# Expert phase epilogue: a separate buffer for the last block's down-projection weights, and the order of the Scalar engine's output evacuation in the final step

A Trainium2 kernel in raw Bass, reviewed for correctness before it was run.

## The reference

~~~python
import math
import jax, jax.numpy as jnp
from jax import lax
import numpy as np
D_MODEL = 1024
BATCH = 1
SEQ = 512
DEPTH = 1
DEC_BATCH = 1
DEC_SEQ = 1024
PAST_LEN = 128
H_RET = 8
DK_RET = 64
DV_RET = 64
RET_CHUNK = 128
H_MLA = 4
MLA_Q_RANK = 256
MLA_KV_RANK = 128
MLA_NOPE = 128
MLA_ROPE = 64
MLA_V = 128
Q_BLOCK = 128
ROPE_BASE = 10000.0
D_MIX = H_RET * DV_RET + H_MLA * MLA_V
D_IN = 2 * H_RET * DK_RET + 2 * H_RET * DV_RET + MLA_Q_RANK + MLA_KV_RANK + MLA_ROPE
N_GROUPS = 4
EXPERTS_PER_GROUP = 8
N_EXPERTS = N_GROUPS * EXPERTS_PER_GROUP
TOP_K = 2
D_EXPERT = 512
MOE_BLOCK = 128
EPS = 1e-6
kernel_name = 'hymba_retnet_mla_hmoe_encoder'
def _rmsnorm(x, g):
    xf = x.astype(jnp.float32)
    y = xf * lax.rsqrt(jnp.mean(xf * xf, axis=-1, keepdims=True) + EPS)
    return (y * g.astype(jnp.float32)).astype(x.dtype)
def _rope_tables(seq, dim):
    inv = 1.0 / (ROPE_BASE ** (jnp.arange(0, dim, 2, dtype=jnp.float32) / dim))
    ang = jnp.arange(seq, dtype=jnp.float32)[:, None] * inv[None, :]
    return jnp.cos(ang), jnp.sin(ang)
def _apply_rope(x, cos, sin):
    half = x.shape[-1] // 2
    xf = x.astype(jnp.float32)
    x1, x2 = xf[..., :half], xf[..., half:]
    c = cos[None, :, None, :]
    s = sin[None, :, None, :]
    return jnp.concatenate([x1 * c - x2 * s, x2 * c + x1 * s], axis=-1).astype(x.dtype)
def _excl_scan(s_chunks, decay_c, reverse):
    def step(carry, s_n):
        return carry * decay_c[None, :, None, None] + s_n, carry
    _, out = lax.scan(step, jnp.zeros_like(s_chunks[0]), s_chunks, reverse=reverse)
    return out
def _retention_bidir(q, k, v, log_decay):
    B, S, H, dk = q.shape
    dv = v.shape[-1]
    C = RET_CHUNK
    N = S // C
    lg = -jnp.exp(log_decay.astype(jnp.float32))
    lf, lb = lg[0], lg[1]
    idx = jnp.arange(C, dtype=jnp.float32)
    diff = idx[:, None] - idx[None, :]
    d_f = jnp.where(diff >= 0, jnp.exp(lf[:, None, None] * jnp.maximum(diff, 0.0)), 0.0)
    d_b = jnp.where(diff < 0, jnp.exp(lb[:, None, None] * jnp.maximum(-diff, 0.0)), 0.0)
    dmat = d_f + d_b
    qc = q.reshape(B, N, C, H, dk)
    kc = k.reshape(B, N, C, H, dk)
    vc = v.reshape(B, N, C, H, dv)
    scores = jnp.einsum('bnihd,bnjhd->bnhij', qc, kc, preferred_element_type=jnp.float32) * dmat[None, None]
    intra = jnp.einsum('bnhij,bnjhe->bnihe', scores, vc.astype(jnp.float32))
    w_kf = jnp.exp(lf[None, :] * (C - 1 - idx)[:, None])
    w_kb = jnp.exp(lb[None, :] * idx[:, None])
    s_f = jnp.einsum('bnjhd,bnjhe->nbhde', kc * w_kf[None, None, :, :, None], vc.astype(jnp.float32))
    s_b = jnp.einsum('bnjhd,bnjhe->nbhde', kc * w_kb[None, None, :, :, None], vc.astype(jnp.float32))
    st_f = _excl_scan(s_f, jnp.exp(lf * C), reverse=False)
    st_b = _excl_scan(s_b, jnp.exp(lb * C), reverse=True)
    q_f = qc * jnp.exp(lf[None, :] * (idx + 1.0)[:, None])[None, None, :, :, None]
    q_b = qc * jnp.exp(lb[None, :] * (C - idx)[:, None])[None, None, :, :, None]
    inter = jnp.einsum('bnihd,nbhde->bnihe', q_f, st_f) + jnp.einsum('bnihd,nbhde->bnihe', q_b, st_b)
    return (intra + inter).reshape(B, S, H, dv)
def _mla_attention(qn, qr, kn, kr, v):
    B, S, H, dn = qn.shape
    dr = qr.shape[-1]
    dv = v.shape[-1]
    nq = S // Q_BLOCK
    scale = (dn + dr) ** -0.5
    qn_b = qn.reshape(B, nq, Q_BLOCK, H, dn).swapaxes(0, 1)
    qr_b = qr.reshape(B, nq, Q_BLOCK, H, dr).swapaxes(0, 1)
    def attend(args):
        qnb, qrb = args
        s = (jnp.einsum('bqhd,bkhd->bhqk', qnb, kn, preferred_element_type=jnp.float32)
             + jnp.einsum('bqhr,bkr->bhqk', qrb, kr, preferred_element_type=jnp.float32)) * scale
        p = jax.nn.softmax(s, axis=-1)
        return jnp.einsum('bhqk,bkhd->bqhd', p.astype(v.dtype), v)
    o = lax.map(attend, (qn_b, qr_b))
    return o.swapaxes(0, 1).reshape(B, S, H * dv)
def _hier_moe(h, w_rg, w_re, w_g, w_u, w_d):
    B, S, D = h.shape
    T = B * S
    xt = h.reshape(T, D)
    pg = jax.nn.softmax(jnp.einsum('td,dg->tg', xt, w_rg, preferred_element_type=jnp.float32), axis=-1)
    g_sel = jnp.argmax(pg, axis=-1)
    p_sel = jnp.take_along_axis(pg, g_sel[:, None], axis=1)
    le = jnp.einsum('td,de->te', xt, w_re, preferred_element_type=jnp.float32).reshape(T, N_GROUPS, EXPERTS_PER_GROUP)
    le_sel = jnp.take_along_axis(le, g_sel[:, None, None], axis=1)[:, 0]
    pe = jax.nn.softmax(le_sel, axis=-1)
    top_p, top_i = lax.top_k(pe, TOP_K)
    top_p = top_p / jnp.sum(top_p, axis=-1, keepdims=True)
    gate = p_sel * top_p
    eid = g_sel[:, None] * EXPERTS_PER_GROUP + top_i
    A = T * TOP_K
    flat_e = eid.reshape(A)
    flat_tok = jnp.repeat(jnp.arange(T, dtype=jnp.int32), TOP_K)
    flat_w = gate.reshape(A)
    order = jnp.argsort(flat_e)
    se = flat_e[order]
    counts = jnp.bincount(flat_e, length=N_EXPERTS)
    starts = jnp.cumsum(counts) - counts
    pcounts = (counts + MOE_BLOCK - 1) // MOE_BLOCK * MOE_BLOCK
    pends = jnp.cumsum(pcounts)
    pstarts = pends - pcounts
    dest = pstarts[se] + (jnp.arange(A, dtype=jnp.int32) - starts[se])
    P = (A + MOE_BLOCK - 1) // MOE_BLOCK * MOE_BLOCK + N_EXPERTS * MOE_BLOCK
    nb = P // MOE_BLOCK
    tok_sorted = flat_tok[order]
    x_pad = jnp.zeros((P, D), h.dtype).at[dest].set(xt[tok_sorted])
    blk_e = jnp.minimum(jnp.searchsorted(pends, jnp.arange(nb, dtype=pends.dtype) * MOE_BLOCK, side='right'), N_EXPERTS - 1)
    def expert_block(args):
        xb, e = args
        return (jax.nn.silu(xb @ w_g[e]) * (xb @ w_u[e])) @ w_d[e]
    y_pad = lax.map(expert_block, (x_pad.reshape(nb, MOE_BLOCK, D), blk_e)).reshape(P, D)
    contrib = (y_pad[dest] * flat_w[order][:, None]).astype(h.dtype)
    y = jnp.zeros((T, D), h.dtype).at[tok_sorted].add(contrib)
    return y.reshape(B, S, D)
def _layer(x, g_mix, w_in, ret_log_decay, ret_gn_g, mla_q_norm_g, w_q_up, mla_kv_norm_g, w_kv_up,
           w_out, g_ffn, w_router_group, w_router_expert, w_exp_gate, w_exp_up, w_exp_down):
    B, S, _ = x.shape
    h = _rmsnorm(x, g_mix)
    proj = jnp.einsum('bsd,de->bse', h, w_in)
    sizes = [H_RET * DK_RET, H_RET * DK_RET, H_RET * DV_RET, H_RET * DV_RET, MLA_Q_RANK, MLA_KV_RANK, MLA_ROPE]
    cuts = []
    acc = 0
    for sz in sizes[:-1]:
        acc += sz
        cuts.append(acc)
    rq, rk, rv, rg, cq, ckv, kr = jnp.split(proj, cuts, axis=-1)
    cos_r, sin_r = _rope_tables(S, DK_RET)
    q = _apply_rope(rq.reshape(B, S, H_RET, DK_RET), cos_r, sin_r)
    k = _apply_rope(rk.reshape(B, S, H_RET, DK_RET), cos_r, sin_r) * (DK_RET ** -0.5)
    v = rv.reshape(B, S, H_RET, DV_RET)
    ret = _retention_bidir(q, k, v, ret_log_decay)
    mu = jnp.mean(ret, axis=-1, keepdims=True)
    var = jnp.mean(jnp.square(ret - mu), axis=-1, keepdims=True)
    ret = ((ret - mu) * lax.rsqrt(var + EPS)).reshape(B, S, H_RET * DV_RET) * ret_gn_g.astype(jnp.float32)
    ret_out = (jax.nn.silu(rg.astype(jnp.float32)) * ret).astype(x.dtype)
    cos_m, sin_m = _rope_tables(S, MLA_ROPE)
    qh = jnp.einsum('bsr,re->bse', _rmsnorm(cq, mla_q_norm_g), w_q_up).reshape(B, S, H_MLA, MLA_NOPE + MLA_ROPE)
    qn = qh[..., :MLA_NOPE]
    qr = _apply_rope(qh[..., MLA_NOPE:], cos_m, sin_m)
    kvh = jnp.einsum('bsr,re->bse', _rmsnorm(ckv, mla_kv_norm_g), w_kv_up).reshape(B, S, H_MLA, MLA_NOPE + MLA_V)
    kn = kvh[..., :MLA_NOPE]
    vm = kvh[..., MLA_NOPE:]
    krr = _apply_rope(kr.reshape(B, S, 1, MLA_ROPE), cos_m, sin_m)[:, :, 0]
    mla_out = _mla_attention(qn, qr, kn, krr, vm)
    mix = jnp.concatenate([ret_out, mla_out], axis=-1)
    x = x + jnp.einsum('bse,ed->bsd', mix, w_out)
    x = x + _hier_moe(_rmsnorm(x, g_ffn), w_router_group, w_router_expert, w_exp_gate, w_exp_up, w_exp_down)
    return x
def setup_inputs(seed: int = 0) -> dict:
    key = jax.random.key(seed)
    ks = jax.random.split(key, 20)
    f32 = jnp.float32
    nrm = lambda k, shape, scale: jax.random.normal(k, shape, f32) * scale
    base_decay = -(5.0 + jnp.arange(H_RET, dtype=f32)) * math.log(2.0)
    return {
        'x_prompt': nrm(ks[0], (BATCH, SEQ, D_MODEL), 1.0),
        'x_sample': nrm(ks[1], (DEC_BATCH, DEC_SEQ, D_MODEL), 1.0),
        'g_mix': 1.0 + nrm(ks[2], (DEPTH, D_MODEL), 0.01),
        'w_in': nrm(ks[3], (DEPTH, D_MODEL, D_IN), D_MODEL ** -0.5),
        'ret_log_decay': base_decay[None, None, :] + nrm(ks[4], (DEPTH, 2, H_RET), 0.1),
        'ret_gn_g': 1.0 + nrm(ks[5], (DEPTH, H_RET * DV_RET), 0.01),
        'mla_q_norm_g': 1.0 + nrm(ks[6], (DEPTH, MLA_Q_RANK), 0.01),
        'w_q_up': nrm(ks[7], (DEPTH, MLA_Q_RANK, H_MLA * (MLA_NOPE + MLA_ROPE)), MLA_Q_RANK ** -0.5),
        'mla_kv_norm_g': 1.0 + nrm(ks[8], (DEPTH, MLA_KV_RANK), 0.01),
        'w_kv_up': nrm(ks[9], (DEPTH, MLA_KV_RANK, H_MLA * (MLA_NOPE + MLA_V)), MLA_KV_RANK ** -0.5),
        'w_out': nrm(ks[10], (DEPTH, D_MIX, D_MODEL), D_MIX ** -0.5),
        'g_ffn': 1.0 + nrm(ks[11], (DEPTH, D_MODEL), 0.01),
        'w_router_group': nrm(ks[12], (DEPTH, D_MODEL, N_GROUPS), D_MODEL ** -0.5),
        'w_router_expert': nrm(ks[13], (DEPTH, D_MODEL, N_EXPERTS), D_MODEL ** -0.5),
        'w_exp_gate': nrm(ks[14], (DEPTH, N_EXPERTS, D_MODEL, D_EXPERT), D_MODEL ** -0.5),
        'w_exp_up': nrm(ks[15], (DEPTH, N_EXPERTS, D_MODEL, D_EXPERT), D_MODEL ** -0.5),
        'w_exp_down': nrm(ks[16], (DEPTH, N_EXPERTS, D_EXPERT, D_MODEL), D_EXPERT ** -0.5),
        'g_final': 1.0 + nrm(ks[17], (D_MODEL,), 0.01),
    }
def reference(x_prompt, x_sample, g_mix, w_in, ret_log_decay, ret_gn_g, mla_q_norm_g, w_q_up,
              mla_kv_norm_g, w_kv_up, w_out, g_ffn, w_router_group, w_router_expert,
              w_exp_gate, w_exp_up, w_exp_down, g_final):
    def trunk(x):
        for l in range(DEPTH):
            x = _layer(x, g_mix[l], w_in[l], ret_log_decay[l], ret_gn_g[l], mla_q_norm_g[l], w_q_up[l],
                       mla_kv_norm_g[l], w_kv_up[l], w_out[l], g_ffn[l], w_router_group[l],
                       w_router_expert[l], w_exp_gate[l], w_exp_up[l], w_exp_down[l])
        return _rmsnorm(x, g_final)
    y_prompt = trunk(x_prompt)
    y_sample = trunk(x_sample)
    return (y_prompt, y_sample)
_drawn_inputs = setup_inputs
def setup_inputs(seed=0):
    import zlib
    import numpy as np
    out = dict(_drawn_inputs(seed))
    spreads = {}
    factors = {'g_mix': 3.03,
     'ret_gn_g': 5.763,
     'mla_q_norm_g': 8.0,
     'mla_kv_norm_g': 7.256,
     'g_ffn': 3.097,
     'g_final': 5.744}
    for name, (base, spread) in spreads.items():
        noise = np.random.default_rng([zlib.crc32(name.encode()), seed]).standard_normal(out[name].shape)
        drawn = base * np.exp(spread * noise) if base else spread * noise
        out[name] = __import__('jax').numpy.asarray(drawn.astype(out[name].dtype))
    for name, factor in factors.items():
        out[name] = (out[name] * factor).astype(out[name].dtype)
    return out
~~~

## The kernel before

This version passed the check below.

Parts that the change does not touch are left out, as marked.

~~~python
from contextlib import ExitStack
import numpy as np
import concourse.bass as bass
from concourse import mybir
F32 = mybir.dt.float32
F32R = mybir.dt.float32r
BF16 = mybir.dt.bfloat16
I32 = mybir.dt.int32
U32 = mybir.dt.uint32
ALU = mybir.AluOpType
ACT = mybir.ActivationFunctionType
AX = mybir.AxisListType
P = 128
D = 1024
KD = D // P
SEQS = ((0, 4), (4, 8))
TILES = 12
TOK = TILES * P
HR, DR = 8, 64
RW = HR * DR
HM, NOPE, ROPE, VD = 4, 128, 64, 128
QRANK, KVRANK = 256, 128
CW = QRANK + KVRANK + ROPE
D_IN = 4 * RW + CW
EPS = 1e-6
M_KT, M_V, M_CT = 0, 512, 1024
M_W = 1536
W_QN, W_KT, W_VT, W_QR, W_CAT = 0, 1024, 1536, 2048, 2560
# ... lines 29 to 64 left out
def phase_sem(nc, sems, name):
    sems.append(nc.alloc_semaphore(name))
    return sems[-1]
SPACE_WORDS = 36504
class Space:
    KEYS, WORK, Q_HI, Q_LO, VALUES = 0, 8192, 12288, 17920, 14336
    ST, PARTS, TABS, KV, TURNED_HI, TURNED_LO = 14336, 18944, 19968, 23040, 25088, 29184
    ROPE, IDENT, ABSORB, SMALL = 33280, 34816, 34944, 36480
# ... lines 73 to 82 left out
def phase_project(nc, block, sems, space, lat, x_all, x_turned_all, w_in, g_mix, g_q, g_kv, rope, ident_d, log_decay, gn_g, dist_d, index_d, span_d,
                  mid, mixT, w_cat):
    shared, absorb, ident = space.shared, space.absorb, space.ident
    with ExitStack() as ctx:
# ... lines 87 to 89 left out
        N = TILES
        NST = 6
        HW = DR // 2
# ... lines 93 to 138 left out
        V, K, Q, C, G = range(5)
        COLS = {Q: (0, RW), K: (RW, RW), V: (2 * RW, RW), G: (3 * RW, RW), C: (4 * RW, CW)}
        SLOT = {K: 2, V: 1, Q: 0, G: 2, C: 1}
# ... lines 142 to 145 left out
        s_const, s_tabs, s_eps = sem("const"), sem("tabs"), sem("eps")
        s_raw, s_raw2 = ([sem(f"{n}{i}") for i in range(NST)] for n in ("raw", "raw2_"))
        s_whi, s_wlo = sem("whi"), sem("wlo")
        s_row, s_x, s_hi, s_lo = sem("row"), sem("x"), sem("hi"), sem("lo")
# ... lines 150 to 169 left out
        for first, tiles in SEQS:
            for t in range(first, first + tiles):
                if t > first and not last_of(t):
                    scan_steps.append((t, slice(0, DR), t, t + 1))
                if last_of(t):
                    scan_steps += [(t, slice(DR, P), i + 1, i) for i in range(t - 2, first - 1, -1)]
        TAIL = sum(1 for step in scan_steps if step[0] == N - 1)
# ... lines 177 to 181 left out
        def _(sp):
# ... lines 183 to 191 left out
            def load_w(m):
                k, cols, _, _, raw = piece(m)
                if m >= NST:
                    sp.wait_ge(s_wlo, m - NST + 1)
                sp.dma_start(raw, w_v[:, k, cols]).then_inc(s_raw[m % NST], 16)
            def keep_kv(t):
                sp.wait_ge(s_ktev, t + 1)
# ... lines 199 to 244 left out
        def _(pool):
# ... lines 246 to 259 left out
            for m in range(2 * KD, 5 * KD):
                k, cols, _, _, raw = piece(m)
                pool.wait_ge(s_wlo, m - NST + 1)
                pool.dma_start(raw, w_v[:, k, cols]).then_inc(s_raw2[m % NST], 16)
            pool.wait_ge(s_tabs, 160)
            def gated(t):
# ... lines 266 to 437 left out
        def _(act):
# ... lines 439 to 445 left out
            def split_w(m):
                k, _, hi, _, raw = piece(m)
                if m < 2 * KD:
                    act.wait_ge(s_raw[m % NST], 16 * (m // NST + 1))
                else:
                    act.wait_ge(s_raw2[m % NST], 16 * ((m - 2 * KD) // NST + 1))
                if m // KD == C:
                    act.wait_ge(s_pv, N)
                if m // KD == G:
                    act.wait_ge(s_pk, N)
                nc.scalar.activation(hi, raw, ACT.Copy, scale=g_col[:, k:k + 1]).then_inc(s_whi, 1)
            def square(t):
                act.wait_ge(s_row, 16 * (t + 1))
# ... lines 459 to 478 left out
            def take_own(t):
                act.wait_ge(s_own, t + 1)
                if not last_of(t):
                    ins = nc.scalar.copy(st[t + 1][0:DR].rearrange("p h d -> p (h d)"), pS[0:DR, :])
                if not first_of(t):
                    ins = nc.scalar.copy(st[t - 1][DR:P].rearrange("p h d -> p (h d)"), pS[DR:P, :])
                ins.then_inc(s_ownev, 1)
# ... lines 486 to 604 left out
        def _(dve):
# ... lines 606 to 609 left out
            def split_w(m):
                k, _, hi, lo, raw = piece(m)
                dve.wait_ge(s_whi, m + 1)
                nc.vector.scalar_tensor_tensor(out=lo, in0=raw, scalar=g_col[:, k:k + 1], in1=hi.bitcast(F32),
                                               op0=ALU.mult, op1=ALU.subtract).then_inc(s_wlo, 1)
            def invert(t):
# ... lines 616 to 827 left out
OUT_HI = ((15, 18), (16, 19), (11, 3), (0, 1), (2, 4), (14, 17), (26, 27), (10, 30))
OUT_LO = ((21, 24), (22, 25), (13, 8), (5, 6), (7, 9), (20, 23), (29, 28), (12, 31))
# ... lines 830 to 832 left out
SCALE = float(NOPE + ROPE) ** -0.5
# ... lines 834 to 898 left out
def phase_latent(nc, block, sems, space, lat, ahead, x_all, w_out, mixT, turn_last, take_last, bank_of_turned, bank_of_outputs):
    with ExitStack() as ctx:
# ... lines 901 to 940 left out
        NG_ = len(groups)
        units = [(s, h, b, j) for s, h, b in groups for j in range(4)]
        NU = len(units)
# ... lines 944 to 1024 left out
        def _(pe):
# ... lines 1026 to 1143 left out
            def weigh(g, part):
                s, h, b = groups[g]
                at = slot(g, 0)
                first, tiles = SEQS[s]
                pe.wait_ge(s_plo, done[4 * g + 4])
# ... lines 1149 to 1153 left out
                for k in range(4 * part, 4 * part + 4):
                    ins = three_passes(pe, po[:], v_hi[:, first + k, :], v_lo[:, first + k, :],
                                       pT3_hi[:, at + k, :], pT3_lo[:, at + k, :], k == 0, k == tiles - 1)
                ins.then_inc(s_o, 1)
            def weigh_last(pair):
# ... lines 1159 to 1231 left out
        def _(act):
# ... lines 1233 to 1275 left out
            def expo(u):
                S = SEQS[units[u][0]][1] * P
# ... lines 1278 to 1285 left out
            def take_hi(u, part):
                g, j = u // 4, u % 4
                for i, c in list(enumerate(banks(u)))[part]:
                    act.wait_ge(s_pt, done[u] + i + 1)
                    if slot_read(g):
                        act.wait_ge(s_o, slot_read(g) - (1 if g > HM and i == 0 else 0))
                    at = slot(g, i)
                    nc.scalar.copy(pT3_hi[:, at:at + 4, j * P:(j + 1) * P],
                                   pt[:, c * 512:(c + 1) * 512].rearrange("p (k i) -> p k i", k=4)
                                   ).then_inc(s_phi, 1)
# ... lines 1296 to 1380 left out
        def _(dve):
# ... lines 1382 to 1431 left out
            def peak(u):
                S = SEQS[units[u][0]][1] * P
# ... lines 1434 to 1436 left out
            def normalize(u):
                S = SEQS[units[u][0]][1] * P
# ... lines 1439 to 1446 left out
            def take_lo(u):
# ... lines 1448 to 1450 left out
                for i, c in enumerate(banks(u)):
                    if i:
                        between(u)
                    dve.wait_ge(s_phi, done[u] + i + 1)
                    at = slot(u // 4, i)
                    nc.vector.tensor_tensor(pT3_lo[:, at:at + 4, j * P:(j + 1) * P],
                                            pt[:, c * 512:(c + 1) * 512].rearrange("p (k i) -> p k i", k=4),
                                            pT3_hi[:, at:at + 4, j * P:(j + 1) * P].bitcast(F32),
                                            ALU.subtract).then_inc(s_plo, 1)
            def between(u):
# ... lines 1461 to 1515 left out
NE, NG, EPG = 32, 4, 8
FE = 512
ROWS = TILES * P
MORE = 2 * ROWS // (P + 1)
AHEAD = 5
EARLY = 3
NBLK = NE + MORE + AHEAD
NEVER = 1.0e30
NOWHERE = 1 << 20
def raw_span(j):
    return slice(2048 * (j % 2), 2048 * (j % 2 + 1))
KB = 1024
SHARED_WORDS, SPLIT_WORDS, PLAIN_WORDS = 16384, 11264, 25536
class Map:
    def __init__(self, arena, start):
        self.arena, self.next = arena, start
    def at(self, shape, dt, offset):
        count = 1
        for n in shape[1:]:
            count *= n
        words = count * (2 if dt == BF16 else 4) // 4
        view = self.arena[0:shape[0], offset // 4:offset // 4 + words]
        if dt not in (F32, F32R):
            view = view.bitcast(dt)
        if len(shape) == 3:
            return view.rearrange("p (a b) -> p a b", a=shape[1])
        if len(shape) == 4:
            return view.rearrange("p (a b c) -> p a b c", a=shape[1], b=shape[2])
        return view
    def add(self, shape, dt=F32):
        count = 1
        for n in shape[1:]:
            count *= n
        offset = self.next
        self.next += (count * (2 if dt == BF16 else 4) + 31) // 32 * 32
        return self.at(shape, dt, offset)
class Experts:
    def __init__(self, shared, split, plain, even_lo, odd_gate, odd_rest, x_late, sem):
        self.x_late = x_late
        halves = Map(split, 32 * KB)
        self.w_hi = [shared[:, m * 4096:(m + 1) * 4096] for m in range(3)]
        self.w_lo = [[even_lo[:, m * 4096:(m + 1) * 4096] for m in range(3)],
                     [shared[:, 12288:16384], split[:, 0:4096], split[:, 4096:8192]]]
        self.xT_hi, self.xT_lo = halves.add([P, D], F32R), halves.add([P, D], F32R)
        self.hT_hi, self.hT_lo = halves.add([P, FE], F32R), halves.add([P, FE], F32R)
        place = Map(plain, 84 * KB)
        self.raw = [[place.at([P, 4096], F32, 16 * m * KB) for m in range(3)],
                    [odd_gate, odd_rest[:, 0:4096], odd_rest[:, 4096:8192]]]
        self.y_sb = [place.at([P, D], F32, (48 + 4 * i) * KB) for i in range(2)]
        self.xg = [place.at([P, D], F32, (56 + 4 * i) * KB) for i in range(2)]
        self.act_g, self.h_sb = place.at([P, FE], F32, 80 * KB), place.at([P, FE], F32, 82 * KB)
        sb = place.add
        self.ident = sb([P, P])
        self.g_row, self.eps = sb([P, D]), sb([P, 1])
        self.lists = sb([P, NE, 2], I32)
        self.late, self.mid = ([sb([P, 2], I32) for _ in range(2)] for _ in range(2))
        self.code = [sb([P, 1], I32) for _ in range(2)]
        self.gate = [sb([P, 1]) for _ in range(2)]
        self.ssq, self.root, self.rstd = (sb([P, TILES + 3]) for _ in range(3))
        self.spare = sb([P, 1], I32)
        self.blocks = sb([1, 2, NBLK], I32)
        self.n_pairs = sb([1, 2], I32)
        self.first = sb([P, 1], I32)
        self.end = place.next
        self.s_raw = [[sem(f"raw{half}_{m}") for m in range(3)] for half in range(2)]
        self.s_whi = [sem(f"whi{m}") for m in range(3)]
        self.s_wlo = [sem(f"wlo{m}") for m in range(3)]
        self.s_gate, self.s_up, self.s_y = sem("gate"), sem("up"), sem("y")
        self.s_pairs, self.s_first = sem("pairs"), sem("first")
    def used(self, m):
        return (self.s_gate, self.s_up, self.s_y)[m]
    def load(self, sp, w_exp, e, m, half):
        sp.dma_start(self.raw[half][m][:, 0:4096], w_exp[m][e]).then_inc(self.s_raw[half][m], 16)
    def upper(self, eng, m, r, half):
        eng.wait_ge(self.s_raw[half][m], 16 * (r + 1))
        eng.wait_ge(self.used(m), 2 * r + half)
        eng.copy(self.w_hi[m], self.raw[half][m][:, 0:4096]).then_inc(self.s_whi[m], 1)
    def lower(self, eng, m, r, half):
        eng.wait_ge(self.s_whi[m], 2 * r + half + 1)
        eng.tensor_tensor(self.w_lo[half][m], self.raw[half][m][:, 0:4096], self.w_hi[m].bitcast(F32),
                          ALU.subtract).then_inc(self.s_wlo[m], 1)
def phase_mix(nc, block, sems, shared, split, plain, acc, ex, ahead, mixT, x_all, g_ffn, w_rg, w_re, ident_d, route_d, blocks_d, x_mid,
              h_rows, table, s_tick, s_tock, w_exp):
    with ExitStack() as ctx:
        def sem(name):
            return phase_sem(nc, sems, "d_" + name)
        halves, place = Map(split, 0), Map(plain, ex.end)
        sb = place.add
        blocks, n_pairs = ex.blocks, ex.n_pairs
        mT_hi, mT_lo = halves.at([P, 2, D], F32R, 0), halves.at([P, 2, D], F32R, 8 * KB)
        x2, h_sb = place.at([P, 2, D], F32, 48 * KB), place.at([P, 2, D], F32, 56 * KB)
        mx_places, xr_places = place.at([P, 2, D], F32, 64 * KB), place.at([P, 2, D], F32, 72 * KB)
        def mx(t, half):
            return ahead.mx[1] if isinstance(t, int) and t == 1 else mx_places[:, half, :]
        def xr(t, half):
            return ahead.xr if isinstance(t, int) and t == 0 else xr_places[:, half, :]
        hT = place.at([P, D], F32, 80 * KB)
        empty = place.at([P, NE * ROWS // P * 2], I32, 56 * KB)
        upto = place.at([P, MORE + AHEAD, NE], F32, 64 * KB)
        uses = place.at([P, MORE + AHEAD, NE], F32, 68 * KB)
        ident, g_row = ex.ident, ex.g_row
        route = sb([P, 2 * NE + 2 * P])
# ... lines 1618 to 1654 left out
        def _(sp):
# ... lines 1656 to 1662 left out
            for t in range(TILES):
# ... lines 1664 to 1673 left out
                if t in (3, 5, 7):
                    ex.load(sp, w_exp, 0, (t - 3) // 2, 0)
                elif t == 9:
                    ex.load(sp, w_exp, 1, 2, 1)
            sp.wait_ge(s_po, TILES)
            for m in range(2):
                ex.load(sp, w_exp, 1, m, 1)
        @block.gpsimd
        def _(pool):
# ... lines 1683 to 1699 left out
            def tile(r, half, last):
# ... lines 1701 to 1706 left out
                pool.dma_start(h_rows[t], h_sb[:, half, :]).then_inc(s_keep[half], 16)
                if not (isinstance(t, int) and t == 0):
                    enter(t - 1, 1 - half)
            def enter(t, half):
# ... lines 1711 to 1730 left out
        def _(pe):
            def project(t, half, b, ks):
                if b == 0 and 0 in ks:
                    pe.wait_ge(s_mlo, t + 1)
                    pe.wait_ge(s_x2, t - 1 if not isinstance(t, int) else max(0, t - 1))
                for k in ks:
                    rows = slice(k * P, (k + 1) * P)
# ... lines 1738 to 1755 left out
            def tile(r, half, last):
                t = 2 * r + half
                if not last:
                    project(t + 1, 1 - half, 0, range(KD))
                if not (isinstance(t, int) and t == 0):
                    place_in_queue(t - 1)
                pe.wait_ge(s_x2, t + 1)
                pe.wait_ge(s_htev, 2 * t)
                for b in range(2):
# ... lines 1765 to 1767 left out
                    ins.then_inc(s_ht, 1)
                if not last:
                    project(t + 1, 1 - half, 1, range(KD // 2))
                pe.wait_ge(s_htev, 2 * t + 2)
# ... lines 1772 to 1779 left out
                ins.then_inc(s_r, 1)
                if not last:
                    project(t + 1, 1 - half, 1, range(KD // 2, KD))
                if not (isinstance(t, int) and t == 0):
                    match_places(t - 1)
            pairs(pe, TILES, tile)
# ... lines 1786 to 1791 left out
        def _(act):
            def split(t, r, half):
                act.wait_ge(s_in[half], 16 * (r + 1))
                act.wait_ge(s_po, t - 1 if not isinstance(t, int) else max(0, t - 1))
                nc.scalar.copy(mT_hi[:, half, :], mx(t, half)).then_inc(s_mhi, 1)
            split(1, 0, 1)
# ... lines 1798 to 1803 left out
            def tile(r, half, last):
# ... lines 1805 to 1811 left out
                nc.scalar.activation(root[:], ssq[:], ACT.Sqrt, bias=eps[:], scale=1.0 / D).then_inc(s_root, 1)
                if not (isinstance(r, int) and r == TILES // 2 - 1):
                    split(t + 2, r + 1, half)
                if not last:
                    take_turned(t)
                act.wait_ge(s_odds, t + 1)
# ... lines 1818 to 1823 left out
        def _(dve):
# ... lines 1825 to 1874 left out
            def tile(r, half, last):
# ... lines 1876 to 1883 left out
                else:
                    nc.vector.tensor_tensor(x2[:, half, :], po[half], xr(t, half), ALU.add).then_inc(s_x2, 1)
                if not (isinstance(t, int) and t == 0):
                    queue(t - 1, 1 - half, not (isinstance(t, int) and t == 1))
                dve.wait_ge(s_root, t + 1)
                nc.vector.reciprocal(rstd[:], root[:]).then_inc(s_rstd, 1)
                dve.wait_ge(s_rstd, t + 1)
                nc.vector.scalar_tensor_tensor(out=h_sb[:, half, :], in0=x2[:, half, :], scalar=rstd[:, 0:1],
                                               in1=g_row[:], op0=ALU.mult, op1=ALU.mult).then_inc(s_h, 1)
                if not (isinstance(r, int) and r == TILES // 2 - 1):
                    split(t + 2, half)
                dve.wait_ge(s_r, t + 1)
# ... lines 1896 to 1935 left out
            tail.chain(nc.vector.tensor_scalar(who[:], who[:], float(NE - 1), None, ALU.min))
            tail.chain(nc.vector.tensor_tensor(base[:], step_no[:], gone[:], ALU.subtract))
            tail.chain(nc.vector.tensor_scalar(base[:], base[:], 1.0, float(P), ALU.add, ALU.mult))
            nc.vector.tensor_copy(blocks[:, 0, NE:], who[0:1, :])
            nc.vector.tensor_scalar(blocks[:, 1, NE:], base[0:1, :], float(ROWS - P), None, ALU.min)
            tail.chain(nc.vector.tensor_scalar(many_i[:, 0:1], incl[:, NE - 1:NE], float(NE + 1), None, ALU.add))
            tail.chain(nc.vector.tensor_scalar(many_i[:, 0:1], many_i[:, 0:1], 1, None, ALU.logical_shift_right))
            nc.vector.tensor_copy(n_pairs[:, 0:1], many_i[0:1, 0:1])
            nc.vector.tensor_scalar(n_pairs[:, 1:2], many_i[0:1, 0:1], float(-NE // 2), None, ALU.add).then_inc(ex.s_pairs, 1)
        return s_h, count_blocks, enter_last, entered
def phase_experts(nc, block, sems, split, plain, acc, ex, w_exp, h_rows, table, s_tick, x_mid, g_final, out, s_normed, count_blocks,
                  enter_last, entered):
    KF = FE // P
    with ExitStack() as ctx:
        def sem(name):
            return phase_sem(nc, sems, "e_" + name)
        ident, w_hi, w_lo, raw = ex.ident, ex.w_hi, ex.w_lo, ex.raw
        lists, late, mid, code, xg, y_sb, gate = ex.lists, ex.late, ex.mid, ex.code, ex.xg, ex.y_sb, ex.gate
        xT_hi, xT_lo, act_g, h_sb = ex.xT_hi, ex.xT_lo, ex.act_g, ex.h_sb
        hT_hi, hT_lo, g_row, eps = ex.hT_hi, ex.hT_lo, ex.g_row, ex.eps
        ssq, root, rstd = ex.ssq, ex.root, ex.rstd
        blocks, n_pairs = ex.blocks, ex.n_pairs
        x_place = [raw[0][1], raw[0][0], ex.x_late]
        x_sum = [x_place[t // 4][:, (t % 4) * D:(t % 4 + 1) * D] for t in range(TILES)]
        py, px = acc[:, 0:1024], acc[:, 2048:3072]
        pg, pu, ph = acc[:, 1024:1536], acc[:, 1536:2048], acc[:, 3072:3584]
        s_const = sem("const")
        s_raw, s_whi, s_wlo = ex.s_raw, ex.s_whi, ex.s_wlo
        s_xt, s_xhi, s_xlo = sem("xt"), sem("xhi"), sem("xlo")
        s_lists, s_copied, s_coded = sem("lists"), sem("copied"), sem("coded")
        s_late, s_xg, s_store = ([sem(f"{n}{i}") for i in range(2)] for n in ("late", "xg", "store"))
        s_gate, s_up, s_y = ex.s_gate, ex.s_up, ex.s_y
        s_silu, s_h, s_ht, s_hhi, s_hlo = (sem(n) for n in ("silu", "h", "ht", "hhi", "hlo"))
        s_ya, s_yd = sem("ya"), sem("yd")
        s_eps = sem("eps")
        s_xmid = [sem(f"xmid{j}") for j in range(6)]
        s_sq, s_root, s_rstd, s_out, s_kept = (sem(n) for n in ("sq", "root", "rstd", "out", "kept"))
        s_diag, s_across, s_both, s_twice, s_index = (sem(n) for n in ("diag", "across", "both", "twice", "index"))
        s_za, s_zb, s_late_out = sem("za"), sem("zb"), sem("late_out")
        py_end, p_twice, p_across = acc[:, 1024:2048], px, acc[:, 3584:3584 + P]
        diag, both = h_sb[:, 0:P], h_sb[:, P:2 * P]
        id_a, id_b, hits = (h_sb[:, 2 * P + i:2 * P + i + 1] for i in range(3))
        order = list(range(4, 8)) + list(range(4)) + list(range(8, TILES))
        hT_whole, w_whole = act_g, raw[1][2]
        spare_row = y_sb[1][:, 0:512].bitcast(BF16)
        span = raw_span
        def last_pair(eng):
            return eng.value_load(n_pairs[0:1, 1:2], min_val=0, max_val=(MORE + 1) // 2) + (NE // 2 - 1)
        def each_block(eng, body):
            for half in range(2):
                body(0, half, False)
            eng.wait_ge(ex.s_pairs, 1)
            last = last_pair(eng)
            with eng.Fori(1, last) as r:
                for half in range(2):
                    body(r, half, False)
            for half in range(2):
                body(last, half, True)
            return last
        @block.sync
        def _(sp):
            sp.wait_ge(s_normed, TILES)
            sp.dma_start(g_row[:], g_final.partition_broadcast(P)).then_inc(s_const, 16)
            def load(n, half, pieces):
                e = expert(n)
                for m in pieces:
                    sp.wait_ge(ex.used(m), n - 1)
                    ex.load(sp, w_exp, e, m, half)
            def expert(n):
                return n if isinstance(n, int) else sp.value_load(blocks[0:1, 0, bass.ds(n, 1)], min_val=0,
                                                                  max_val=NE - 1)
            def step(r, half):
                n = 2 * r + half
                load(n, half, (0, 1))
                load(n - 1, 1 - half, (2,))
            load(2, 0, (0, 1))
            step(1, 1)
            sp.wait_ge(ex.s_pairs, 1)
            last = last_pair(sp)
            with sp.Fori(2, last) as r:
                for half in range(2):
                    step(r, half)
            for half in range(2):
                step(last, half)
            load(2 * last + 1, 1, (2,))
            for half in range(2):
                sp.wait_ge(s_store[half], 16 * last)
            def fetch(j):
                sp.dma_start(x_place[j // 2][:, span(j)].rearrange("p (t n) -> p t n", t=2),
                             x_mid[2 * j:2 * j + 2].rearrange("t p n -> p t n")).then_inc(s_xmid[j], 16)
            def keep(i):
                sp.wait_ge(s_out, i + 1)
                sp.dma_start(out[order[i]], x_sum[order[i]]).then_inc(s_kept, 16)
            for j in (2, 3, 0, 1):
                fetch(j)
            sp.wait_ge(s_gate, 2 * last + 2)
            for j in (4, 5):
                fetch(j)
            for i in range(TILES):
                keep(i)
            sp.wait_ge(s_kept, 16 * TILES)
            sp.wait_ge(s_late_out, 32)
        @block.gpsimd
        def _(pool):
            x_rows = x_mid.rearrange("t p n -> (t p) n")
            by_place = table.rearrange("(r x) a -> r (x a)", x=NE)
            def gather_rows(half, index):
                pool.indirect_dma_start(out=xg[half][:], out_offset=None, in_=h_rows,
                                        in_offset=bass.IndirectOffsetOnAxis(ap=index, axis=0),
                                        bounds_check=ROWS - 1, oob_is_err=False).then_inc(s_xg[half], 16)
            def add_rows(n, half, index):
                pool.wait_ge(s_ya, n + 1)
                pool.wait_ge(s_yd, n + 1)
                settle_waits(pool, s_tick)
                pool.indirect_dma_start(out=x_rows, out_offset=bass.IndirectOffsetOnAxis(ap=index, axis=0),
                                        in_=y_sb[half][:], in_offset=None, bounds_check=ROWS - 1,
                                        oob_is_err=False, compute_op=ALU.add).then_inc(s_store[half], 16)
            def list_late(half, n):
                row = pool.value_load(blocks[0:1, 1, bass.ds(n, 1)], min_val=0, max_val=ROWS - P)
                e = pool.value_load(blocks[0:1, 0, bass.ds(n, 1)], min_val=0, max_val=NE - 1)
                pool.dma_start(late[half][:], by_place[bass.ds(row, P), bass.ds(2 * e, 2)]).then_inc(s_late[half], 16)
            pool.wait_ge(ex.s_first, 1)
            settle_waits(pool, s_tick)
            gather_rows(0, ex.first[:, 0:1])
            enter_last(pool)
            entered(pool)
            pool.dma_start(lists.rearrange("p e a -> p (e a)"), by_place[0:P, :]).then_inc(s_lists, 16)
            pool.wait_ge(s_lists, 16)
# ... lines 2064 to 2134 left out
        def _(pe):
# ... lines 2136 to 2169 left out
            transpose_rows(1, 0)
            def step(r, half, final):
                n = 2 * r + half
                pe.wait_ge(s_xlo, 2 * (n + 1))
                pe.wait_ge(s_h, n)
                take_in(0, pg, n, half).then_inc(s_gate, 1)
                take_in(1, pu, n, half).then_inc(s_up, 1)
                if not (final and half):
                    pe.wait_ge(s_xg[1 - half], 16 * (r + half + 1))
                    transpose_rows(0, 1 - half)
# ... lines 2180 to 2188 left out
            for k in range(KF):
                if k == 0:
                    pe.wait_ge(s_raw[1][2], 16 * (last + 1))
                for b in range(2):
                    ins = pe.matmul(py_end[:, b * 512:(b + 1) * 512], hT_whole[:, k * P:(k + 1) * P],
                                    w_whole[:, k * D + b * 512:k * D + (b + 1) * 512], start=k == 0, stop=k == KF - 1)
            ins.then_inc(s_y, 1)
            pe.wait_ge(s_diag, 1)
            pe.matmul(p_across, ex.ones, diag, start=True, stop=True).then_inc(s_across, 1)
            pe.wait_ge(s_both, 1)
            pe.wait_ge(s_ya, 2 * last + 1)
            pe.wait_ge(s_yd, 2 * last + 1)
            for b in range(2):
                cols = slice(b * 512, (b + 1) * 512)
                ins = pe.matmul(p_twice[:, cols], both, y_sb[0][:, cols], start=True, stop=True)
            ins.then_inc(s_twice, 1)
        @block.scalar
        def _(act):
            def split(j, r, half):
                ex.upper(nc.scalar, j, r, half)
            def rows_hi(n):
                for b in range(2):
                    act.wait_ge(s_xt, 2 * n + b + 1)
                    nc.scalar.copy(xT_hi[:, b * 512:(b + 1) * 512], px[:, b * 512:(b + 1) * 512]).then_inc(s_xhi, 1)
            def take_y(n, r, half):
                act.wait_ge(s_y, n + 1)
                act.wait_ge(s_copied, n + 1)
                act.wait_ge(s_store[half], 16 * r)
                nc.scalar.activation(y_sb[half][:, 0:512], py[:, 0:512], ACT.Copy,
                                     scale=gate[half][:, 0:1]).then_inc(s_ya, 1)
            def late(r, half, first):
                n = 2 * r + half
                split(2, r, half)
                act.wait_ge(s_ht, n + 1)
                if not first:
                    act.wait_ge(s_y, n)
                nc.scalar.copy(hT_hi[:], ph[:]).then_inc(s_hhi, 1)
            def step(r, half, final):
                n = 2 * r + half
                again = not (isinstance(r, int) and n == 0)
                if again:
                    split(0, r, half)
                rows_hi(n)
                if final and half:
                    take_y(n - 2, r - 1, half)
                if again:
                    split(1, r, half)
                if isinstance(r, int):
                    if n:
                        late(0, 0, True)
                else:
                    if not (final and half):
                        take_y(n - 2, r - 1, half)
                    late(r if half else r - 1, 1 - half, False)
                act.wait_ge(s_gate, n + 1)
                nc.scalar.activation(act_g[:], pg[:], ACT.Silu).then_inc(s_silu, 1)
            last = each_block(act, step)
            act.wait_ge(s_eps, 1)
            nc.scalar.activation(root[:, TILES + 2:], eps[:], ACT.Sqrt, bias=eps[:])
            def square(i, rows):
                one = slice(i, i + 1)
                nc.scalar.activation(spare_row, rows, ACT.Square, accum_out=ssq[:, one]).then_inc(s_sq, 1)
                act.wait_ge(s_sq, i + 1)
                nc.scalar.activation(root[:, one], ssq[:, one], ACT.Sqrt, bias=eps[:],
                                     scale=1.0 / D).then_inc(s_root, 1)
            for i, t in enumerate(order):
                if i == EARLY:
                    act.wait_ge(s_ht, 2 * last + 2)
                    nc.scalar.copy(hT_whole[:], ph[:]).then_inc(s_hhi, 1)
                    take_y(2 * last, last, 0)
                act.wait_ge(s_xmid[t // 2], 16)
                square(i, x_sum[t])
            act.wait_ge(s_za, 1)
            square(TILES, xg[0][:])
            act.wait_ge(s_zb, 2)
            square(TILES + 1, xg[1][:])
        @block.vector
        def _(dve):
            def split(j, r, half):
                ex.lower(nc.vector, j, r, half)
            def rows_lo(n):
                for b in range(2):
                    cols = slice(b * 512, (b + 1) * 512)
                    dve.wait_ge(s_xhi, 2 * n + b + 1)
                    nc.vector.tensor_tensor(xT_lo[:, cols], px[:, cols], xT_hi[:, cols].bitcast(F32),
                                            ALU.subtract).then_inc(s_xlo, 1)
            def take_y(n, r, half):
                dve.wait_ge(s_y, n + 1)
                dve.wait_ge(s_copied, n + 1)
                dve.wait_ge(s_store[half], 16 * r)
                nc.vector.tensor_scalar(y_sb[half][:, 512:1024], py[:, 512:1024], gate[half][:, 0:1], None,
                                        ALU.mult).then_inc(s_yd, 1)
            nc.vector.memset(eps[:], EPS).then_inc(s_eps, 1)
            def hidden(n):
                dve.wait_ge(s_silu, n + 1)
                dve.wait_ge(s_up, n + 1)
                nc.vector.tensor_tensor(h_sb[:], act_g[:], pu[:], ALU.mult).then_inc(s_h, 1)
            def late(r, half):
                dve.wait_ge(s_hhi, 2 * r + half + 1)
                nc.vector.tensor_tensor(hT_lo[:], ph[:], hT_hi[:].bitcast(F32), ALU.subtract).then_inc(s_hlo, 1)
                split(2, r, half)
            def step(r, half, final):
                n = 2 * r + half
                again = not (isinstance(r, int) and n == 0)
                if again:
                    split(0, r, half)
                    hidden(n - 1)
                rows_lo(n)
                if final and half:
                    take_y(n - 2, r - 1, half)
                if again:
                    split(1, r, half)
# ... lines 2301 to 2306 left out
                else:
                    if not (final and half):
                        take_y(n - 2, r - 1, half)
                    late(r if half else r - 1, 1 - half)
            last = each_block(dve, step)
# ... lines 2312 to 2320 left out
            for i, t in enumerate(order):
                if i == EARLY:
                    take_y(2 * last, last, 0)
                    dve.wait_ge(s_copied, 2 * last + 2)
                    dve.wait_ge(s_ht, 2 * last + 2)
# ... lines 2326 to 2368 left out
WEIGHTS = {"g_mix": "g_mix", "w_in": "w_in", "log_decay": "ret_log_decay", "gn_g": "ret_gn_g",
# ... lines 2370 to 2378 left out
def build(nc, d, out):
    def scratch(name, shape, dt=F32):
        return nc.dram_tensor("s_" + name, shape, dt, kind="Internal").ap()
# ... lines 2382 to 2386 left out
    with ExitStack() as ctx:
        s_tick, s_tock = (ctx.enter_context(nc.semaphore(n)) for n in ("tick", "tock"))
        shared_base = (nc.sbuf_base + 31) // 32 * 32
        shared = ctx.enter_context(nc.sbuf_tensor("shared", [P, SHARED_WORDS], F32R))
        later = phase_sems(nc, ctx)
        with ExitStack() as first:
            sems = phase_sems(nc, first)
            base = (nc.sbuf_base + 31) // 32 * 32
            first.enter_context(nc.sbuf_tensor("space", [P, SPACE_WORDS + 16], F32))
            space = Space(nc, base, shared, first.enter_context(nc.psum_tensor("pa", [P, 4096], F32)))
# ... lines 2397 to 2402 left out
            phase_latent(nc, block, sems, space, lat, ahead, d["x"], d["w_out"], mixT, *rest)
        w_exp = [d[n].rearrange("e (p k) n -> e p (k n)", p=P) for n in ("w_gate", "w_up", "w_down")]
        sems = later
        split_base = (nc.sbuf_base + 31) // 32 * 32
        split = ctx.enter_context(nc.sbuf_tensor("split", [P, SPLIT_WORDS], F32R))
        plain_base = (nc.sbuf_base + 31) // 32 * 32
        plain = ctx.enter_context(nc.sbuf_tensor("plain", [P, PLAIN_WORDS], F32))
# ... lines 2410 to 2414 left out
        acc = ctx.enter_context(nc.psum_tensor("acc", [P, 4096], F32))
        block = ctx.enter_context(nc.Block())
        s_normed, count_blocks, enter_last, entered = phase_mix(
            nc, block, sems, shared, split, plain, acc, ex, ahead, mixT, d["x"], d["g_ffn"], d["w_rg"], d["w_re"], d["ident"],
            d["route"], d["blocks"], x_mid, h_rows.rearrange("(t p) n -> t p n", p=P), table, s_tick, s_tock, w_exp)
        phase_experts(nc, block, sems, split, plain, acc, ex, w_exp, h_rows, table, s_tick, x_mid, d["g_final"], out,
                      s_normed, count_blocks, enter_last, entered)
def kernel(**inputs):
# ... lines 2423 to 2431 left out
    d = {name[3:]: nc.dram_tensor(name, a.shape, mybir.dt.from_np(a.dtype), kind="ExternalInput").ap()
         for name, a in arrays.items()}
    out = nc.dram_tensor("out", (TILES, P, D), F32, kind="ExternalOutput").ap()
# ... lines 2435 to 2440 left out
~~~

## The change

The last expert block multiplies its down projection directly in fp32, so its weights need no hi/lo split and need not sit in the slot of the odd blocks. The change gives them their own 16 KB of `plain`, at 64 KB, which the buffers of `Experts` otherwise leave unused. Their load can then start without waiting for the previous odd block to release `raw[1][2]`, which hides its latency before the final matmuls. The Scalar engine's `take_y` in the final half step also returns to the place it has in every other step, so that the up-weight split comes first.

~~~diff
--- before.py
+++ after.py
@@ -1562,8 +1562,9 @@
         self.raw = [[place.at([P, 4096], F32, 16 * m * KB) for m in range(3)],
                     [odd_gate, odd_rest[:, 0:4096], odd_rest[:, 4096:8192]]]
         self.y_sb = [place.at([P, D], F32, (48 + 4 * i) * KB) for i in range(2)]
         self.xg = [place.at([P, D], F32, (56 + 4 * i) * KB) for i in range(2)]
+        self.w_last = place.at([P, 4096], F32, 64 * KB)
         self.act_g, self.h_sb = place.at([P, FE], F32, 80 * KB), place.at([P, FE], F32, 82 * KB)
         sb = place.add
         self.ident = sb([P, P])
         self.g_row, self.eps = sb([P, D]), sb([P, 1])
@@ -1975,9 +1976,9 @@
         py_end, p_twice, p_across = acc[:, 1024:2048], px, acc[:, 3584:3584 + P]
         diag, both = h_sb[:, 0:P], h_sb[:, P:2 * P]
         id_a, id_b, hits = (h_sb[:, 2 * P + i:2 * P + i + 1] for i in range(3))
         order = list(range(4, 8)) + list(range(4)) + list(range(8, TILES))
-        hT_whole, w_whole = act_g, raw[1][2]
+        hT_whole, w_whole = act_g, ex.w_last
         spare_row = y_sb[1][:, 0:512].bitcast(BF16)
         span = raw_span
         def last_pair(eng):
             return eng.value_load(n_pairs[0:1, 1:2], min_val=0, max_val=(MORE + 1) // 2) + (NE // 2 - 1)
@@ -2016,9 +2017,9 @@
                 for half in range(2):
                     step(r, half)
             for half in range(2):
                 step(last, half)
-            load(2 * last + 1, 1, (2,))
+            sp.dma_start(ex.w_last, w_exp[2][expert(2 * last + 1)]).then_inc(s_raw[1][2], 16)
             for half in range(2):
                 sp.wait_ge(s_store[half], 16 * last)
             def fetch(j):
                 sp.dma_start(x_place[j // 2][:, span(j)].rearrange("p (t n) -> p t n", t=2),
@@ -2228,18 +2229,15 @@
                 again = not (isinstance(r, int) and n == 0)
                 if again:
                     split(0, r, half)
                 rows_hi(n)
-                if final and half:
-                    take_y(n - 2, r - 1, half)
                 if again:
                     split(1, r, half)
                 if isinstance(r, int):
                     if n:
                         late(0, 0, True)
                 else:
-                    if not (final and half):
-                        take_y(n - 2, r - 1, half)
+                    take_y(n - 2, r - 1, half)
                     late(r if half else r - 1, 1 - half, False)
                 act.wait_ge(s_gate, n + 1)
                 nc.scalar.activation(act_g[:], pg[:], ACT.Silu).then_inc(s_silu, 1)
             last = each_block(act, step)
~~~

## The check

The check is the build for the chip, then a run in the instruction-level simulator with its race detector on. The run must end, and the outputs must be finite and agree with the reference within bounds. The ways it can end:

A. it passes
B. a data race: two accesses to the same memory (SBUF, PSUM or DRAM) that nothing orders, a PSUM bank conflict among them
C. a semaphore race: a wait that different increments can meet, or an increment or clear that is not ordered with a wait and can change what the wait sees
D. deadlock or hang: instructions wait on each other for ever, whether the build finds the cycle, the simulator stops, or the run times out
E. NaN or inf turns up in an output or on the way
F. wrong values: finite, but they differ from the reference by more than the check allows
G. a read of memory that was never written or still holds another tile's data, or an access out of bounds
H. the build refuses the kernel: no space, an operand or instruction that the hardware rules do not allow, or a check of the builder such as low-precision accumulation
I. the chip stops the program with an error

## The review, before the run

**Placement.** `place.at([P, 4096], F32, 64 * KB)` covers 64 to 80 KB of `plain`. `xg` ends at 64 KB and `act_g` starts at 80 KB, so there is no overlap inside `Experts`. Phase mix uses the same bytes for `mx_places`, `xr_places`, `upto` and `uses` (28·32·4 = 3584 bytes each). Their last readers come before the increment of `ex.s_pairs`, which SP waits on before its loop.

`x_late` is passed in from lines not shown. Its fetch waits for `s_gate` at `2 * last + 2`, which fits an alias of gate-weight memory rather than this gap. Shape and dtype match the DRAM side, and `expert(2 * last + 1)` stays within `NBLK` = 60 (last ≤ 27, index ≤ 55).

**Scalar engine order.** In the final half step `take_y(2*last-1)` now follows `split(1, last, 1)`.
- That split needs `s_raw[1][1]` and `s_up >= 2*last+1`, both produced without this `take_y`.
- PE's up projection of the last block needs the split, which now precedes `take_y`.
- The order equals that of the non-final steps, so no cycle appears. Bank use by ACT and DVE is unchanged.

**Later SP steps.** The removed load waited for `s_y >= 2*last`. The fetches into `raw[0]` still follow `s_store[half] >= 16 * last`, which implies the same thing.

**Counts on `s_raw[1][2]`.** The loads are for blocks 1, 3, …, 2·last−1 and then `w_last`: last+1 loads in all. PE's `pe.wait_ge(s_raw[1][2], 16 * (last + 1))` needs every increment, so that wait is sound.

**Which increments can meet the earlier wait.** This is the place that deserves the least trust. `upper(2, last-1, 1)` on ACT waits for `s_raw[1][2] >= 16*last`, meant for the load of block 2·last−1 into `raw[1][2]`.

Before the change, the next DMA on this semaphore went through `sp.wait_ge(ex.used(m), n - 1)`, that is `s_y >= 2*last`. The down projection of block 2·last−1 had then finished, so ACT's wait had passed. Every load keeps this invariant: the next DMA on a slot's semaphore is issued only after the previous one was consumed.

The new `sp.dma_start(ex.w_last, ...)` has no wait of its own. What SP has already waited for is:
- `s_gate >= 2*last` and `s_up >= 2*last`, from `load(2*last+1, 1, (0, 1))`: the input projections of block 2·last−1;
- `s_y >= 2*last-1`, from `load(2*last, 0, (2,))`: the down projection of block 2·last−2.

None of these follows ACT's wait. In step (last, 0), ACT itself waits for `s_y >= 2*last-1` in `take_y`, evacuates, and only then enters `late(last-1, 1)` with the `16*last` wait. So SP may issue `w_last` while that wait is pending and the load of block 2·last−1 is still in flight.

Starting at 16·(last−1), the 16 needed increments can then be a mixture from the two DMAs. With 10 from the first and 6 from the second, ACT would copy a partly stale `raw[1][2]`. The Trainium skill's "DMA: Bandwidth & Descriptors" describes this case: a transfer's engines finish independently, two in-flight DMAs on one semaphore can satisfy a wait early, and issuing both from one queue does not order their completions.

The destination moved but the semaphore did not. Elsewhere the kernel gives several concurrent transfers semaphores of their own, for example `s_xmid[j]`, `s_raw[half][m]` and the NST `raw` semaphores. A dedicated semaphore for `w_last` would close the gap.

**Numerics.** The last block's fp32 matmul is the same as before; only the address of its weights differs.

If the detector treated same-queue DMA completions as ordered, the kernel would pass. The separate `s_xmid` semaphores for fetches from one queue suggest that it does not.

Chances: A 17%, B 5%, C 71%, D 2%, E 1%, F 2%, G 1%, H 1%, I 0%.

Forecast: C.

## The result

The version failed with a semaphore race.

~~~text
SemaphoreRace: SP (I-9956) increments semaphore 107:e_raw1_2 from 240 to 256 and is not ordered after Activation (I-11974)'s wait for it >= 240, which can be met by SP (I-9904) (incremented it to 240) and also by this update: on hardware the wait may pass after either.
~~~

## The repair

A later version passed the same check. Against the failing version:

~~~diff
--- before.py
+++ after.py
@@ -1956,19 +1956,19 @@
         hT_hi, hT_lo, g_row, eps = ex.hT_hi, ex.hT_lo, ex.g_row, ex.eps
         ssq, root, rstd = ex.ssq, ex.root, ex.rstd
         blocks, n_pairs = ex.blocks, ex.n_pairs
         x_place = [raw[0][1], raw[0][0], ex.x_late]
         x_sum = [x_place[t // 4][:, (t % 4) * D:(t % 4 + 1) * D] for t in range(TILES)]
         py, px = acc[:, 0:1024], acc[:, 2048:3072]
         pg, pu, ph = acc[:, 1024:1536], acc[:, 1536:2048], acc[:, 3072:3584]
         s_const = sem("const")
         s_raw, s_whi, s_wlo = ex.s_raw, ex.s_whi, ex.s_wlo
-        s_xt, s_xhi, s_xlo = sem("xt"), sem("xhi"), sem("xlo")
+        s_last, s_xt, s_xhi, s_xlo = sem("last"), sem("xt"), sem("xhi"), sem("xlo")
         s_lists, s_copied, s_coded = sem("lists"), sem("copied"), sem("coded")
         s_late, s_xg, s_store = ([sem(f"{n}{i}") for i in range(2)] for n in ("late", "xg", "store"))
         s_gate, s_up, s_y = ex.s_gate, ex.s_up, ex.s_y
         s_silu, s_h, s_ht, s_hhi, s_hlo = (sem(n) for n in ("silu", "h", "ht", "hhi", "hlo"))
         s_ya, s_yd = sem("ya"), sem("yd")
         s_eps = sem("eps")
         s_xmid = [sem(f"xmid{j}") for j in range(6)]
         s_sq, s_root, s_rstd, s_out, s_kept = (sem(n) for n in ("sq", "root", "rstd", "out", "kept"))
         s_diag, s_across, s_both, s_twice, s_index = (sem(n) for n in ("diag", "across", "both", "twice", "index"))
@@ -2012,19 +2012,19 @@
             load(2, 0, (0, 1))
             step(1, 1)
             sp.wait_ge(ex.s_pairs, 1)
             last = last_pair(sp)
             with sp.Fori(2, last) as r:
                 for half in range(2):
                     step(r, half)
             for half in range(2):
                 step(last, half)
-            sp.dma_start(ex.w_last, w_exp[2][expert(2 * last + 1)]).then_inc(s_raw[1][2], 16)
+            sp.dma_start(ex.w_last, w_exp[2][expert(2 * last + 1)]).then_inc(s_last, 16)
             for half in range(2):
                 sp.wait_ge(s_store[half], 16 * last)
             def fetch(j):
                 sp.dma_start(x_place[j // 2][:, span(j)].rearrange("p (t n) -> p t n", t=2),
                              x_mid[2 * j:2 * j + 2].rearrange("t p n -> p t n")).then_inc(s_xmid[j], 16)
             def keep(i):
                 sp.wait_ge(s_out, i + 1)
                 sp.dma_start(out[order[i]], x_sum[order[i]]).then_inc(s_kept, 16)
             for j in (2, 3, 0, 1):
@@ -2183,19 +2183,19 @@
                     turn_hidden(0)
                 else:
                     give_out(n - 1, 1 - half, (0, 1, 2))
                     turn_hidden(n)
                     give_out(n - 1, 1 - half, (3,)).then_inc(s_y, 1)
             last = each_block(pe, step)
             pe.wait_ge(s_hhi, 2 * last + 2)
             for k in range(KF):
                 if k == 0:
-                    pe.wait_ge(s_raw[1][2], 16 * (last + 1))
+                    pe.wait_ge(s_last, 16)
                 for b in range(2):
                     ins = pe.matmul(py_end[:, b * 512:(b + 1) * 512], hT_whole[:, k * P:(k + 1) * P],
                                     w_whole[:, k * D + b * 512:k * D + (b + 1) * 512], start=k == 0, stop=k == KF - 1)
             ins.then_inc(s_y, 1)
             pe.wait_ge(s_diag, 1)
             pe.matmul(p_across, ex.ones, diag, start=True, stop=True).then_inc(s_across, 1)
             pe.wait_ge(s_both, 1)
             pe.wait_ge(s_ya, 2 * last + 1)
             pe.wait_ge(s_yd, 2 * last + 1)
~~~

## Which parts matter

Each of these was run through the same check:

- only the part of the repair at lines 1965 to 1965 (from `s_xt, s_xhi, s_xlo = sem("xt"), sem("xhi"), sem("xlo")`) of the failing version: failed with a semaphore race, as before
- the repair without its part at lines 2021 to 2021 (from `sp.dma_start(ex.w_last, w_exp[2][expert(2 * last + 1)]).then_inc(s_raw`) of the failing version: failed with a semaphore race, as before
- the repair without its part at lines 2192 to 2192 (from `pe.wait_ge(s_raw[1][2], 16 * (last + 1))`) of the failing version: deadlocked ("DeadlockException: Deadlock detected! / simulate(): machine quiescent with 48 timeline(s) still parked — deadlock: /   core 0 I-10671: parked on SemWait { wait: SyncWait { sync_type: semaphore, id: 188, ant_name: Some("e_kept"), wait_mode: sem_ge_imm, wait_value: Some(192), wait_reg: None }, receive_overhead_ns: 8 }")

## Why

The cause is `sp.dma_start(ex.w_last, w_exp[2][expert(2 * last + 1)]).then_inc(s_raw[1][2], 16)`. It keeps the semaphore of the odd down-projection slot, but drops the wait on `s_y` that `load` used to make first.

**Counts.** The semaphore gets 16 from block 1's load in the mix phase (`ex.load(sp, w_exp, 1, 2, 1)` at `t == 9`). It then gets 16 for each of blocks 3, 5, … up to 2·last−1, which makes 16·last. The `w_last` load brings it to 16·(last+1).

The tool reports an update from 240 to 256, so last is 15 if that update is the `w_last` load. No other load fits. After block 1's, each ordinary load of an odd block n on this semaphore waits for `s_y >= n - 1`, which means the previous odd block has been given out.

The wait for 240 is `eng.wait_ge(self.s_raw[half][m], 16 * (r + 1))` with r = 14, half = 1, m = 2. ACT makes it in `late(14, 1, False)`, called from `step(15, 0)`. It is meant for block 29's load, which is the update to 240 that the tool gives to I-9904.

**Order.** In `step(15, 0)` SP issues block 29's down load. In `step(15, 1)` it waits for `s_gate` and `s_up` at 30 and for `s_y` at 29, and then issues `w_last`. The gate and up values concern block 29's input projections, whose splits ACT makes in its step for block 29. `s_y` at 29 concerns block 28.

ACT reaches the wait for 240 only in its step for block 30, after `take_y(28, …)`. None of SP's waits therefore follows it, and the increment to 256 can also meet it. Before the change, `load(2 * last + 1, 1, (2,))` waited for `s_y` at 30. That means block 29's down projection had finished, so ACT's wait had passed.

**Repair.** Three lines work together.
- The declaration of `s_last` is needed, but changes nothing alone: with only that part the race stayed.
- Moving the DMA's increment to `s_last` removes the second update that could meet ACT's wait. The repair without this line failed with the same race.
- PE's `pe.wait_ge(s_last, 16)` must go with it. In the run without that line, PE still asks `s_raw[1][2]` for 256, while the loads left on it bring only 240. That wait stands before PE's final matmuls and their `ins.then_inc(s_y, 1)`, and no instruction supplies the missing 16. This is a missing increment and not a cycle. The printed message names one parked instruction, on `e_kept` at 192, without its engine; the links from PE to it lie in lines left out.

This cures the fault and does not only silence the check. `w_last` has its own memory, its own semaphore with one increment, and one printed wait. The wait for 240 can be met only by the fifteen slot loads, each after the first ordered after the wait for the one before it.

The new place at 64 KB and the moved `take_y` are unchanged in the passing version and have nothing to do with the fault. The move affects only the final step with half = 1, while the racing wait is in the step with half = 0.

Putting `sp.wait_ge(ex.used(2), 2 * last)` back before the DMA should also restore the order, at the cost of the earlier start (not run). The runs do not show whether the two transfers overlapped, nor whether any value came out wrong.

## On a chip

It could do harm: if `w_last`'s engines post increments while block 29's load is still landing, ACT can pass at 240 and split a `raw[1][2]` that partly holds what the preceding odd block left there, which can give finite wrong values. This rests on the Trainium skill's "DMA: Bandwidth & Descriptors", which reports stale reads on trn2 when two DMAs in flight share a semaphore, and on the order of waits in the code. No run shows how often the two loads would overlap.

## The review in hindsight

The review was right in both cause and letter. It did not stop at the total, where last+1 loads match PE's wait for `16 * (last + 1)`, but asked which increments could meet the earlier wait for `16*last`.

The deciding step was listing what SP had already waited for and setting it against ACT's program order: "None of these follows ACT's wait." The tool's 240 and 256 are those two values with last = 15, and its proposed cure, "A dedicated semaphore for `w_last`", is the repair.

The closing hedge, "If the detector treated same-queue DMA completions as ordered, the kernel would pass," named what was left open: the order between the two loads. The message settles it, since it says that the wait can be met by the earlier update "and also by this update".

## What to carry to other kernels

When a transfer gets a new destination so that it can start earlier, check its semaphore separately from its memory: the dropped wait may also have kept its increment behind an earlier wait on the same semaphore. For each increment that a DMA makes on a shared semaphore, find every wait with a lower threshold and prove that the wait has passed, or that all the increments it counts have landed, before the increment can happen; a correct total at the last wait does not show this. If there is no such order, give the transfer its own semaphore and move both the increment and its waiter, since moving only one of them here left either the race or a deadlock.
